# A change to a kernel

A Trainium2 kernel in raw Bass. Each change is traced through the code before it is run; then its result is given, and at the end why.

## The inputs

From the reference program:

~~~python
D_MODEL = 1024
BATCH = 1
SEQ = 512
DEPTH = 2
D_MIX = D_MODEL
N_MIXERS = 4
GROUP_WIDTH = D_MIX // N_MIXERS
N_GROUP_HEADS = 4
HEAD_DIM = GROUP_WIDTH // N_GROUP_HEADS
N_IN_SLICES = 10
D_IN = N_IN_SLICES * GROUP_WIDTH
LRU_CONV = 4
LRU_C = 8.0
HGRN_CHUNK = 64
POOL_WINDOWS = (2, 4, 8, 16)
SCONV_WIDTH = 3
D_FF = 2816
N_EXPERTS = 8
TOP_K = 2
D_FF_EXPERT = 3584
ROW_BLOCK = 128
NORM_EPS = 1e-6
HEAD_NORM_EPS = 1e-5
N_DENSE = (DEPTH + 1) // 2
N_MOE = DEPTH // 2
kernel_name = 'hybrid_lru_hgrn2_pool_sconv_moe'
F32 = jnp.float32
_drawn_inputs = setup_inputs
def setup_inputs(seed: int = 0) -> dict:
    key = jax.random.key(seed)
    ks = jax.random.split(key, 32)
    def nrm(k, shape, fan_in):
        return jax.random.normal(k, shape, F32) * (fan_in ** -0.5)
    u = jax.random.uniform(ks[9], (DEPTH, GROUP_WIDTH), F32, minval=0.9, maxval=0.999)
    a0 = u ** (1.0 / LRU_C)
    lru_lambda = jnp.log(a0) - jnp.log1p(-a0)
    return {
        'x': jax.random.normal(ks[0], (BATCH, SEQ, D_MODEL), F32),
        'w_in': nrm(ks[1], (DEPTH, D_MODEL, D_IN), D_MODEL),
        'w_out': nrm(ks[2], (DEPTH, D_MIX, D_MODEL), D_MIX),
        'lru_conv_w': nrm(ks[3], (DEPTH, LRU_CONV, GROUP_WIDTH), LRU_CONV),
        'lru_conv_b': 0.01 * jax.random.normal(ks[4], (DEPTH, GROUP_WIDTH), F32),
        'lru_w_a': nrm(ks[5], (DEPTH, N_GROUP_HEADS, HEAD_DIM, HEAD_DIM), HEAD_DIM),
        'lru_b_a': 0.01 * jax.random.normal(ks[6], (DEPTH, GROUP_WIDTH), F32),
        'lru_w_x': nrm(ks[7], (DEPTH, N_GROUP_HEADS, HEAD_DIM, HEAD_DIM), HEAD_DIM),
        'lru_b_x': 0.01 * jax.random.normal(ks[8], (DEPTH, GROUP_WIDTH), F32),
        'lru_lambda': lru_lambda,
        'hgrn_lower_bounds': 0.1 * jax.random.normal(ks[10], (DEPTH, GROUP_WIDTH), F32),
        'hgrn_norm_g': 1.0 + 0.02 * jax.random.normal(ks[11], (DEPTH, HEAD_DIM), F32),
        'pool_w': nrm(ks[12], (DEPTH, len(POOL_WINDOWS), HEAD_DIM, HEAD_DIM), HEAD_DIM),
        'pool_scale': 1.0 + 0.1 * jax.random.normal(ks[13], (DEPTH, GROUP_WIDTH), F32),
        'sconv_w': nrm(ks[14], (DEPTH, SCONV_WIDTH, GROUP_WIDTH), SCONV_WIDTH),
        'norm_mix_g': 1.0 + 0.02 * jax.random.normal(ks[15], (DEPTH, D_MODEL), F32),
        'norm_ffn_g': 1.0 + 0.02 * jax.random.normal(ks[16], (DEPTH, D_MODEL), F32),
        'ffn_w_gate': nrm(ks[17], (N_DENSE, D_MODEL, D_FF), D_MODEL),
        'ffn_w_up': nrm(ks[18], (N_DENSE, D_MODEL, D_FF), D_MODEL),
        'ffn_w_down': nrm(ks[19], (N_DENSE, D_FF, D_MODEL), D_FF),
        'moe_w_router': nrm(ks[20], (N_MOE, D_MODEL, N_EXPERTS), D_MODEL),
        'moe_w1': nrm(ks[21], (N_MOE, N_EXPERTS, D_MODEL, D_FF_EXPERT), D_MODEL),
        'moe_w3': nrm(ks[22], (N_MOE, N_EXPERTS, D_MODEL, D_FF_EXPERT), D_MODEL),
        'moe_w2': nrm(ks[23], (N_MOE, N_EXPERTS, D_FF_EXPERT, D_MODEL), D_FF_EXPERT),
        'final_norm_g': 1.0 + 0.02 * jax.random.normal(ks[24], (D_MODEL,), F32),
    }
def setup_inputs(seed=0):
    import zlib
    import numpy as np
    out = dict(_drawn_inputs(seed))
    spreads = {}
    factors = {'lru_b_a': 46.381,
     'lru_b_x': 50.467,
     'hgrn_lower_bounds': 4.547,
     'hgrn_norm_g': 3.12,
     'final_norm_g': 8.139}
    for name, (base, spread) in spreads.items():
        noise = np.random.default_rng([zlib.crc32(name.encode()), seed]).standard_normal(out[name].shape)
        drawn = base * np.exp(spread * noise) if base else spread * noise
        out[name] = __import__('jax').numpy.asarray(drawn.astype(out[name].dtype))
    for name, factor in factors.items():
        out[name] = (out[name] * factor).astype(out[name].dtype)
    return out
~~~

## The kernel

This version passes the check below. Parts that the changes do not touch are left out, as marked.

~~~python
from contextlib import ExitStack
import numpy as np
import concourse.bass as bass
from concourse import mybir
F32 = mybir.dt.float32
F32R = mybir.dt.float32r
I32 = mybir.dt.int32
U32 = mybir.dt.uint32
U8 = mybir.dt.uint8
ALU = mybir.AluOpType
ACT = mybir.ActivationFunctionType
AX = mybir.AxisListType
P = 128
D = 1024
KT = D // P
T = 512
NT = T // P
# ... lines 18 to 23 left out
NE = 8
# ... lines 25 to 30 left out
N_IN = len(ORDER)
N_OUT = D // GW
# ... lines 33 to 35 left out
MOE0 = LAYER1 + N_IN + N_OUT
CW = 512
EC = FE // CW
NW = P + 24
IP = 6 * EC
AHEAD = 4
TAIL = NW - P
# ... lines 43 to 48 stand in the diff
COLS = {}
_at = 0
for _name, _n in (("conv_w", 8), ("conv_b", 2), ("b_a", 2), ("b_x", 2), ("lam", 2), ("hlb", 4),
                  ("pool_scale", 2), ("sconv_w", 6), ("ramp", 32), ("norm_g", 256),
                  ("bd_a", 256), ("bd_x", 256), ("bd_p", 256)):
    COLS[_name] = _at
# ... lines 55 to 57 left out
MC_ROW = MC_LIMIT + NE * NT
# ... lines 59 to 62 left out
def build(nc, x, w_in, w_out, w_gate, w_up, w_down, w_router, w1, w3, w2, norm_rows, params, ident,
          masks, moe_const, no_token, token_row, out):
    ctx = ExitStack()
    with ctx:
# ... lines 67 to 78 left out
        def sem(name):
            return ctx.enter_context(nc.semaphore(name))
# ... lines 81 to 114 left out
        mult = sb("mult", full)
# ... lines 116 to 143 left out
        xg = [sb(f"xg{i}", [P, D]) for i in range(2)]
# ... lines 145 to 147 left out
        chosen = at("chosen", [P, 2, T], F32R, xg0)
# ... lines 149 to 160 left out
        token_at = mcon[:, 0:T]
        wr = sb("wr", [P, KT, NE])
        idx = sb("idx", [P, MAX_BLOCKS + 1], U32)
        col = sb("col", [P, 2], U32)
        colf = sb("colf", [P, 2])
        slots = sb("slots", [P, NT, 2], U32)
        tokens = sb("tokens", [P, NT], U32)
        items = sb("items", [1, 64], I32)
        rt = sb("rt", [P, 20, NT * NE])
        assert base[0] <= nc.sbuf_usable_end
        ps = ctx.enter_context(nc.psum_tensor("ps", [P, 8, 512], F32))
# ... lines 172 to 177 left out
        w_hi_done = sem("w_hi_done")
        w_hi_half = sem("w_hi_half")
        w_lo_done = sem("w_lo_done")
        w_used = sem("w_used")
# ... lines 182 to 269 left out
        xt_tr = sem("xt_tr")
        xt_hi_done = sem("xt_hi_done")
        xt_lo_done = sem("xt_lo_done")
        gate_ps = sem("gate_ps")
        up_ps = sem("up_ps")
# ... lines 275 to 284 left out
        y_ps = sem("y_ps")
        ya_ready = sem("ya_ready")
        y_added = sem("y_added")
        yt_tr = sem("yt_tr")
        item_out = sem("item_out")
        y_stored = sem("y_stored")
        yacc_free = sem("yacc_free")
        mult_zeroed = sem("mult_zeroed")
        y_zeroed = sem("y_zeroed")
# ... lines 294 to 303 stand in the diff
        spread_done = sem("spread_done")
        out_stored = [sem(f"out_stored{i}") for i in range(2)]
        read_done = {FG: e_ready, Q: qf_ready, V: v_ready, A_X: ax_read, O_G: og_ready, A_G: ag_ready,
                     "gate": gates_ready, SC: sc_ready, SX: sx_read, SB: sb_read, PL: pl_read}
        def f32(ap):
            return ap.bitcast(F32)
# ... lines 310 to 313 left out
        def output_done(eng, layer, key):
# ... lines 315 to 319 left out
            else:
                eng.wait_ge(w_used, layer * LAYER1 + ORDER.index(s) + 1)
# ... lines 322 to 328 left out
        def raw6(p):
            return raw[:, (MOE0 + p) % 3, :] if p % 6 < 3 else raw2[:, p % 6 - 3, :]
        def raw3(slot, k=KT):
            return raw[:, slot, :].rearrange("p (k n) -> p k n", k=k)
        block = ctx.enter_context(nc.Block())
        @block.sync
        def _(sp):
            for i in range(NT):
                sp.dma_start(h[:, i, :], x[0, i * P:(i + 1) * P, :]).then_inc(x_loaded[i], 16)
                if i == 1:
                    sp.dma_start(grow, norm_rows[0].partition_broadcast(P)).then_inc(grow_first, 16)
            def load(n, src, k=KT):
                if n >= 3:
                    sp.wait_ge(w_lo_done, n - 2)
# ... lines 343 to 345 left out
            for layer in range(DEPTH):
# ... lines 347 to 356 left out
                if layer == 0:
                    with sp.Fori(0, DC) as c:
                        for j in range(3):
                            n = DENSE0 + j
                            sp.wait_ge(w_lo_done, c * 3 + (n - 2))
# ... lines 362 to 370 left out
            def expert(n, e, first=False):
                def load_piece(p, c_, which):
                    kind, half = which
                    at_, slot = n * IP + p, p_static[0] % 6
                    if first and p_static[0] < 3:
                        sp.wait_ge(w_lo_done, MOE0 + p_static[0] - 2)
                    elif first and p_static[0] == 3:
                        sp.wait_ge(logits_turned, 1)
                    else:
                        sp.wait_ge(w_lo_done, at_ + (MOE0 - 5))
# ... lines 381 to 404 left out
            n_items = sp.value_load(items[0:1, 32:33], min_val=2, max_val=MAX_ITEMS)
            with sp.Fori(1, n_items) as n:
                expert(n, sp.value_load(items[0:1, bass.ds(n, 1)], min_val=0, max_val=NE - 1))
            for j in range(AHEAD):
                sp.wait_ge(w_lo_done, n_items * IP + (MOE0 + j - 5))
# ... lines 410 to 417 left out
        def _(pool):
# ... lines 419 to 427 left out
            pool.dma_start(grow, norm_rows[1].partition_broadcast(P)).then_inc(grow_loaded, 16)
            pool.wait_ge(w_used, DENSE0)
# ... lines 430 to 437 left out
            pool.dma_start(grow, norm_rows[2].partition_broadcast(P)).then_inc(grow_loaded, 16)
            pool.wait_ge(ds_done, 2)
            pool.dma_start(grow, norm_rows[3].partition_broadcast(P)).then_inc(grow_loaded, 16)
            pool.wait_ge(w_used, MOE0)
# ... lines 442 to 456 left out
            pool.dma_start(idx[:, :], by_block, allow_slow_non_contiguous=True).then_inc(idx_loaded, 16)
# ... lines 458 to 462 left out
            n_items = pool.value_load(items[0:1, 32:33], min_val=2, max_val=MAX_ITEMS)
            def gather(n, block, b):
                n_rows = (P, TAIL)[b]
                pool.tensor_copy(col[0:n_rows, b:b + 1], idx[0:n_rows, bass.ds(block + b, 1)]).then_inc(col_ready, 1)
                pool.wait_ge(col_ready, n * 2 + (b + 1))
                pool.nop(nofuse=True)
                pool.indirect_dma_start(xg[b][0:n_rows, :], None, hn_dram,
                                        bass.IndirectOffsetOnAxis(ap=col[0:n_rows, b:b + 1], axis=0)) \
                    .then_inc(xg_loaded[b], 16)
            with pool.Fori(0, n_items - 1) as n:
                pool.memset(yacc[:, :, :], 0.0).then_inc(yacc_free, 1)
                pool.memset(yturned[:, :, :], 0.0).then_inc(yacc_free, 1)
                block = pool.value_load(items[0:1, bass.ds(n + 17, 1)], min_val=0, max_val=MAX_BLOCKS - 1)
                for b in range(2):
                    pool.wait_ge(xt_tr, n * 2 + (b + 1))
                    gather(n, block, b)
                block = pool.value_load(items[0:1, bass.ds(n + 16, 1)], min_val=0, max_val=MAX_BLOCKS - 1)
                pool.wait_ge(item_out, n * 4 + 8)
                pool.nop(nofuse=True)
                pool.dma_start(y_dram[bass.ds(block * P, P), :], yacc[:, 0, :]).then_inc(y_stored, 16)
                pool.dma_start(y_dram[bass.ds(block * P + P, TAIL), :], yacc[0:TAIL, 1, :]).then_inc(y_stored, 16)
                pool.wait_ge(y_stored, n * 32 + 32)
                pool.nop(nofuse=True)
# ... lines 486 to 498 stand in the diff
                    if i:
                        pool.wait_ge(early_added, 2 * (i - 1) + j + 1)
                        pool.nop(nofuse=True)
# ... lines 502 to 522 stand in the diff
        def _(pe):
            def mm3(o_, lhi, llo, rhi, rlo, start, stop):
                pe.matmul(o_, lhi, rhi, start=start, stop=False)
                pe.matmul(o_, lhi, rlo, start=False, stop=False)
                return pe.matmul(o_, llo, rhi, start=False, stop=stop)
            def whi(n, k=KT):
                return w_his[:, n % 3, :].rearrange("p (k n) -> p k n", k=k)
            def wlo(n, k=KT):
                return w_los[:, n % 3, :].rearrange("p (k n) -> p k n", k=k)
            def spin(o_, n):
                for _ in range(n):
                    pe.transpose(o_, idt[:, :], idt[:, :])
            def norm_transposes(m):
                for i in range(NT):
                    if i >= 2 and m:
                        spin(ps[:, 0, i * P:(i + 1) * P], 4 * i - 5)
# ... lines 539 to 547 left out
            def project(layer, i):
                s, n = ORDER[i], layer * LAYER1 + i
                pe.wait_ge(*((w_lo_done, n + 1) if n else (first_lo, 1)))
                for u in range(2):
# ... lines 552 to 560 left out
                    else:
                        for k in range(KT):
                            if i == 0 and u == 0:
                                pe.wait_ge(in_lo, (2 * layer) * KT + k + 1)
                                if n == 0 and k == KT // 2:
                                    pe.wait_ge(w_lo_done, 1)
# ... lines 567 to 569 left out
                    last.then_inc((half_done, w_used)[u], 1)
# ... lines 571 to 601 left out
            def output(layer, j, tiles, ks, stop=False):
                n = layer * LAYER1 + N_IN + j
                for tt in tiles:
# ... lines 605 to 609 left out
                    if stop:
                        last.then_inc(w_used if tt == NT - 1 else out_done, 1)
            def o_of(hd, c):
                return ps[:, (7, 4)[hd % 2], c * P + (hd // 2) * HD:c * P + (hd // 2 + 1) * HD]
            def hgrn_tail(layer):
                first = layer * LAYER1 + N_IN
                pe.wait_ge(pl_read, 2 * (layer + 1))
                pe.wait_ge(w_lo_done, first + 1)
# ... lines 618 to 627 left out
                pe.wait_ge(w_lo_done, first + 2)
# ... lines 629 to 659 left out
                pe.wait_ge(w_lo_done, first + 3)
# ... lines 661 to 675 left out
                pe.wait_ge(w_lo_done, first + 4)
                output(layer, 3, range(NT), LRU_SCONV + POOLED + HGRN, stop=True)
            def dense_chunk(c):
                for j in range(2):
                    n = DENSE0 + j
                    pe.wait_ge(w_lo_done, c * 3 + (n + 1))
                    for ft in range(2):
# ... lines 683 to 688 left out
                        last.then_inc((gu_done, w_used)[ft], 1)
                n = DENSE0 + 2
                pe.wait_ge(w_lo_done, c * 3 + (n + 1))
                for pair in range(2):
                    for ft in range(2):
                        if pair == 0:
                            pe.wait_ge(hid_lo_ready, c * 2 + (ft + 1))
                        for t in range(2):
# ... lines 697 to 704 left out
                            if ft == 1:
                                last.then_inc(w_used if tt == NT - 1 else down_done, 1)
# ... lines 707 to 740 left out
            slot_hi = [w_his[:, (MOE0 + j) % 3, :] for j in range(3)] + [w_hi2[:, j, :] for j in range(3)]
            slot_lo = [w_los[:, (MOE0 + j) % 3, :] for j in range(3)] + [w_lo2[:, j, :] for j in range(3)]
            def up(b, kind, half, p, c_at, release):
                pe.wait_ge(w_lo_done, c_at + (MOE0 + p + 1))
# ... lines 745 to 750 left out
                if release:
                    last.then_inc(w_used, 1)
                elif half == 1:
                    last.then_inc((gate_ps, up_ps)[kind], 1)
# ... lines 755 to 761 left out
            def down(b, half, q, p, c_at, step, release):
# ... lines 763 to 769 left out
                for f in range(4):
                    if f % 2 == 0 and half == 0:
                        pe.wait_ge(w_lo_done, c_at + (MOE0 + p + f // 2 + 1))
# ... lines 773 to 776 left out
                if release:
                    last.then_inc(w_used, 2)
                else:
                    last.then_inc(y_ps, step)
# ... lines 781 to 792 left out
            def item_one(n):
# ... lines 794 to 816 left out
                pe.sem_inc(up_ps, EC)
# ... lines 818 to 820 left out
            def turned_up(kind, f, p, c_at):
                bank = 4 * kind + f
                for k in range(KT):
                    hi_ = slot_hi[(p + k // 4) % 6].rearrange("p (k n) -> p k n", k=4)
                    lo_ = slot_lo[(p + k // 4) % 6].rearrange("p (k n) -> p k n", k=4)
                    if f == 0 and k % 4 == 0:
                        pe.wait_ge(w_lo_done, c_at + (MOE0 + p + k // 4 + 1))
# ... lines 828 to 831 left out
                if f == 1:
                    last.then_inc((gate_ps, up_ps)[kind], 1)
                elif f == 3:
                    last.then_inc(w_used, 2)
            def turned_down(d, p, c_at):
                bank = (4 + d) % 8
                for f in range(4):
                    if d == 0 and f % 2 == 0:
                        pe.wait_ge(w_lo_done, c_at + (MOE0 + p + f // 2 + 1))
# ... lines 841 to 846 left out
                if d == KT - 1:
                    last.then_inc(w_used, 2)
                elif d % 2:
                    last.then_inc(y_ps, 1)
# ... lines 851 to 890 left out
            spin(ps[:, 7, 0:P], 13)
# ... lines 892 to 898 left out
            spin(ps[:, 7, 0:P], 14)
            turned_next = pe.alloc_register("pe_turned_next")
            pe.wait_ge(items_ready, 1)
            n_items = pe.value_load(items[0:1, 32:33], min_val=2, max_val=MAX_ITEMS)
            pe.reg_load(turned_next, items[0:1, 48:49])
            with pe.Fori(0, n_items) as n:
                with pe.If(pe.snap(turned_next, min_val=0, max_val=1) > 0):
# ... lines 906 to 912 stand in the diff
                for half in range(2):
                    s_ = slice(half * 512, (half + 1) * 512)
                    if i == 0:
                        pe.wait_ge(last_lo_done, half + 1)
                    pe.matmul(ps[:, 2 * i + half, :], chosen[:, 0, to], last_hi[0][:, s_], start=True, stop=False)
                    pe.matmul(ps[:, 2 * i + half, :], chosen[:, 0, to], last_lo[0][:, s_], start=False, stop=False)
                for half in range(2):
# ... lines 920 to 922 left out
                    pe.matmul(ps[:, 2 * i + half, :], chosen[0:TAIL, 1, to], last_hi[1][0:TAIL, s_],
                              start=False, stop=False)
                    last = pe.matmul(ps[:, 2 * i + half, :], chosen[0:TAIL, 1, to], last_lo[1][0:TAIL, s_],
                                     start=False, stop=True)
                last.then_inc(spread_done, 1)
        @block.scalar
        def _(act):
            chain = [0]
            def link(ins):
                chain[0] += 1
                ins.then_inc(act_chain, 1)
                act.wait_ge(act_chain, chain[0])
            def round_piece(n):
                act.wait_ge(raw_loaded[n % 3], 16 * (n // 3 + 1))
                if n >= 3:
                    act.wait_ge(w_used, n - 2)
                act.activation(w_his[:, n % 3, :], raw[:, n % 3, :], ACT.Copy).then_inc(w_hi_done, 1)
# ... lines 940 to 955 left out
            def norm_evac(m):
                act.wait_ge(tr_done, 4 * (m + 1))
                for k in range(KT):
                    if m == 0 and k == KT // 2:
                        act.wait_ge(raw_loaded[0], 16)
                        act.activation(w_his[:, 0, PIECE // 2:PIECE], raw[:, 0, PIECE // 2:PIECE], ACT.Copy) \
                            .then_inc(w_hi_done, 1)
# ... lines 963 to 970 left out
            def mixers(layer):
# ... lines 972 to 1026 left out
                act.wait_ge(w_used, first + N_IN)
# ... lines 1028 to 1052 left out
            with act.Fori(0, DC) as c:
                def round_next(j):
                    n = DENSE0 + 3 + j
                    act.wait_ge(raw_loaded[n % 3], c * 16 + 16 * (n // 3 + 1))
                    act.wait_ge(w_used, c * 3 + (n - 2))
                    act.activation(w_his[:, n % 3, :], raw[:, n % 3, :], ACT.Copy).then_inc(w_hi_done, 1)
                round_next(-1)
                for ft in range(2):
                    if ft == 0:
                        act.wait_ge(gu_done, c * 2 + 1)
                    else:
                        act.wait_ge(w_used, c * 3 + (DENSE0 + 1))
# ... lines 1065 to 1073 left out
            slot_hi = [w_his[:, (MOE0 + j) % 3, :] for j in range(3)] + [w_hi2[:, j, :] for j in range(3)]
            def round_ahead(p, at_):
# ... lines 1076 to 1078 left out
                act.wait_ge(w_used, MOE0 if at_ is None else at_.pieces + (MOE0 + p - 5))
                act.activation(slot_hi[p % 6][:, 0:half], raw6(p)[:, 0:half], ACT.Copy).then_inc(w_hi_half, 1)
                act.wait_ge(piece_late[p % 6], landed)
                act.activation(slot_hi[p % 6][:, half:PIECE], raw6(p)[:, half:PIECE], ACT.Copy).then_inc(w_hi_done, 1)
            def silu_block(b, step):
                act.activation(gate_e, ps[:, 2 * b, :], ACT.Silu).then_inc(se_ready, step)
            def turned(b, q, step):
                act.wait_ge(t_done, q * 2 + (b + 1))
                act.activation(ht[:, :, 0, :], ps[:, 4, :].rearrange("p (f t) -> p f t", t=P), ACT.Copy) \
                    .then_inc(ht_hi_done, step)
            def turned_rows(b, n):
                act.wait_ge(xt_tr, n * 2 + (b + 1))
                if b == 0:
                    x_ = ps[:, 0:2, :].rearrange("p a (k t) -> p (a k) t", t=P)
                else:
                    x_ = ps[:, 2, 0:KT * TAIL].rearrange("p (k t) -> p k t", t=TAIL)
                act.activation(xt[:, :, 0, b * P:b * P + (P, TAIL)[b]], x_, ACT.Copy).then_inc(xt_hi_done, 1)
# ... lines 1096 to 1104 left out
            def gate_turned(q, pair):
                b = 2 * pair
                act.activation(gate_n[:, b:b + 2, :], ps[:, b:b + 2, 0:NW], ACT.Copy).then_inc(ga_ready, 1)
            def silu_turned(q, pair):
                act.wait_ge(gs_ready, q * 2 + (pair + 1))
                act.activation(gate_n[:, 2 * pair:2 * pair + 2, :], gate_n[:, 2 * pair:2 * pair + 2, :], ACT.Silu) \
                    .then_inc(se_ready, 1)
            def hidden_turned(q, at_, p):
                act.wait_ge(he_ready, q * 2 + 2)
                act.wait_ge(w_used, at_.pieces + (MOE0 + p))
                act.activation(ht_n[:, :, 0, :], hid_n, ACT.Copy).then_inc(ht_hi_done, 2)
# ... lines 1116 to 1118 left out
            act.activation(rt[:, 9, 4:8], rt[:, 9, 4:8], ACT.Exp).then_inc(par_act, 1)
# ... lines 1120 to 1125 left out
            n_items = act.value_load(items[0:1, 32:33], min_val=2, max_val=MAX_ITEMS)
            def item_one(n):
# ... lines 1128 to 1131 left out
                act.wait_ge(w_used, start_.pieces + (MOE0 + 2))
# ... lines 1133 to 1135 left out
                with act.Fori(0, EC - 1) as c:
# ... lines 1137 to 1140 left out
                    act.wait_ge(w_used, at_.pieces + (MOE0 + 6))
# ... lines 1142 to 1149 left out
            def item_turned(n):
# ... lines 1151 to 1156 left out
                act.wait_ge(w_used, start_.pieces + (MOE0 + 2))
# ... lines 1158 to 1163 left out
                with act.Fori(0, EC - 1) as c:
# ... lines 1165 to 1169 left out
                    act.wait_ge(w_used, at_.pieces + (MOE0 + 6))
# ... lines 1171 to 1180 left out
                act.wait_ge(yacc_free, n * 2 + 2)
# ... lines 1182 to 1186 left out
            with act.Fori(0, n_items) as n:
                turned_form = act.value_load(items[0:1, bass.ds(n + 48, 1)], min_val=0, max_val=1)
# ... lines 1189 to 1200 left out
        def _(dve):
            chain = [0]
            def link(ins):
                chain[0] += 1
                ins.then_inc(dve_chain, 1)
                dve.wait_ge(dve_chain, chain[0])
            def rest_piece(n):
                dve.wait_ge(w_hi_done, n + 1)
                dve.tensor_tensor(w_los[:, n % 3, :], raw[:, n % 3, :], f32(w_his[:, n % 3, :]), ALU.subtract) \
                    .then_inc(w_lo_done, 1)
# ... lines 1211 to 1239 left out
            def norm_evac(m):
                for k in range(KT):
                    if m == 0 and k == KT // 2:
                        dve.wait_ge(w_hi_done, 1)
                        dve.tensor_tensor(w_los[:, 0, PIECE // 2:PIECE], raw[:, 0, PIECE // 2:PIECE],
                                          f32(w_his[:, 0, PIECE // 2:PIECE]), ALU.subtract).then_inc(w_lo_done, 1)
# ... lines 1246 to 1251 left out
            def coefficients(layer):
# ... lines 1253 to 1261 left out
                dve.tensor_tensor(tmp[:, 4:6], lb1, tmp[:, 8:10], ALU.subtract).then_inc(par_dve, 1)
# ... lines 1263 to 1290 left out
            def level_exponents(layer, lv):
# ... lines 1292 to 1296 left out
                dve.tensor_tensor(e_right, right, mid, ALU.subtract).then_inc(ex_ready, 1)
# ... lines 1298 to 1319 left out
            def mixers(layer):
                first = layer * LAYER1
                if layer == 0:
                    norm(0)
                    dve.wait_ge(first_hi, 1)
                    dve.tensor_tensor(w_los[:, 0, 0:PIECE // 2], raw[:, 0, 0:PIECE // 2],
                                      f32(w_his[:, 0, 0:PIECE // 2]), ALU.subtract).then_inc(first_lo, 1)
# ... lines 1327 to 1349 left out
                for i in range(1, N_IN):
# ... lines 1351 to 1360 left out
                    if i == 8:
                        dve.wait_ge(xs_ready, LEVELS * (layer + 1))
                        last = decay[:, :, :].rearrange("p c (n t) -> p (c n) t", t=P)
                        dve.tensor_tensor(ex[1].rearrange("p c (n t) -> p (c n) t", t=P),
                                          last[:, :, P - 1:P].broadcast_to([P, CT * NT, P]), last,
                                          ALU.subtract).then_inc(gl_ready, 1)
# ... lines 1367 to 1501 left out
                for half in range(2):
                    s_ = slice(half * 512, (half + 1) * 512)
                    for tt in range(NT):
                        if tt < NT - 1:
                            dve.wait_ge(out_done, 3 * (4 * layer + 2 * half + 1) + tt + 1)
                        else:
                            dve.wait_ge(w_used, first + N_IN + 2 * half + 2)
# ... lines 1509 to 1526 left out
            def dense_chunk(c, last=False):
                def rest_next(j):
                    n = DENSE0 + 3 + j
                    dve.wait_ge(w_hi_done, c * 3 + (n + 1))
                    dve.tensor_tensor(w_los[:, n % 3, :], raw[:, n % 3, :], f32(w_his[:, n % 3, :]), ALU.subtract) \
                        .then_inc(w_lo_done, 1)
                rest_next(-1)
                for ft in range(2):
# ... lines 1535 to 1537 left out
                    else:
                        dve.wait_ge(w_used, c * 3 + (DENSE0 + 2))
# ... lines 1540 to 1545 left out
                for tt in range(NT):
# ... lines 1547 to 1553 left out
                    else:
                        dve.wait_ge(w_used, c * 3 + (DENSE0 + 3))
# ... lines 1556 to 1571 left out
            dve.tensor_tensor(wr_lo[:, :, :], wr[:, :, :], f32(wr_hi[:, :, :]), ALU.subtract).then_inc(wr_split, 1)
            norm_evac(3)
            dve.wait_ge(logits_turned, 1)
            dve.tensor_copy(fold[0:NE, :], ps[0:NE, 0, :]).then_inc(logits_copied, 1)
# ... lines 1576 to 1595 left out
            dve.tensor_tensor(rt[:, CH, :], rt[:, OH1, :], rt[:, OH2, :], ALU.add).then_inc(route_ready, 1)
            dve.tensor_tensor(rt[:, 9, 4:8], m2, m1, ALU.subtract).then_inc(route_ready, 1)
            slot_hi = [w_his[:, (MOE0 + j) % 3, :] for j in range(3)] + [w_hi2[:, j, :] for j in range(3)]
            slot_lo = [w_los[:, (MOE0 + j) % 3, :] for j in range(3)] + [w_lo2[:, j, :] for j in range(3)]
            def rest_ahead(p, at_):
                n, half = MOE0 + p, PIECE // 2
                dve.wait_ge(w_hi_half, p + 1 if at_ is None else at_ + (p + 1))
                dve.tensor_tensor(slot_lo[p % 6][:, 0:half], raw6(p)[:, 0:half], f32(slot_hi[p % 6][:, 0:half]),
                                  ALU.subtract)
                dve.wait_ge(w_hi_done, n + 1 if at_ is None else at_ + (n + 1))
                dve.tensor_tensor(slot_lo[p % 6][:, half:PIECE], raw6(p)[:, half:PIECE],
                                  f32(slot_hi[p % 6][:, half:PIECE]), ALU.subtract).then_inc(w_lo_done, 1)
            def picked_rows(j):
# ... lines 1609 to 1614 left out
                else:
                    dve.tensor_tensor(xt[:, 6:8, 1, :], ps[:, 2, 0:2 * NW].rearrange("p (k t) -> p k t", t=NW),
                                      f32(xt[:, 6:8, 0, :]), ALU.subtract).then_inc(xt_lo_done, 1)
# ... lines 1618 to 1635 left out
            for j, oh in enumerate((OH1, OH2)):
                link(dve.tensor_tensor(r3(PROD), r3(SLOT), r3(oh), ALU.mult))
                link(dve.tensor_reduce(rt[:, 16, 4 * j:4 * j + 4], r3(PROD), AX.X, ALU.add))
                link(dve.tensor_copy(slots[:, :, j], rt[:, 16, 4 * j:4 * j + 4]))
            dve.tensor_copy(tokens[:, :], mcon[:, MC_TOK:MC_TOK + NT]).then_inc(slots_ready, 1)
            rest_ahead(1, None)
            w3v = [rtw[0:1, i, :].rearrange("p (n e) -> p n e", e=NE) for i in range(5)]
            def over_n(ap):
                return ap.unsqueeze(1).broadcast_to([1, 16, NE])
            n_row = mcon[0:1, MC_N:MC_N + 128].rearrange("p (n e) -> p n e", e=NE)
            e_row = mcon[0:1, MC_E:MC_E + NE]
            rest_of, turned_e, items_e, items_to = (rt[0:1, 17, 8 * i:8 * i + 8] for i in range(4))
            first_item, shift, last_item = (rt[0:1, 14, 8 * i:8 * i + 8] for i in range(3))
            flags = rt[0:1, 16, 8:24]
            link(dve.scalar_tensor_tensor(rest_of, blocks[0:1], -float(P), cnt[0:1], ALU.mult, ALU.add))
            link(dve.scalar_tensor_tensor(turned_e, rest_of, float(TAIL - P), over[0:1, :, 1], ALU.is_le, ALU.mult))
            link(dve.tensor_tensor(items_e, blocks[0:1], turned_e, ALU.subtract))
            link(dve.tensor_tensor_scan(items_to, items_e, zero_row[0:1], 0.0, ALU.add, ALU.add))
            link(dve.tensor_tensor(first_item, items_to, items_e, ALU.subtract))
            link(dve.tensor_tensor(shift, first_block[0:1], first_item, ALU.subtract))
            link(dve.tensor_scalar(last_item, items_to, -1.0, None, ALU.add))
            link(dve.tensor_tensor(w3v[0], n_row, over_n(first_item), ALU.is_ge))
            link(dve.tensor_tensor(w3v[1], n_row, over_n(items_to), ALU.is_ge))
            link(dve.tensor_tensor(w3v[0], w3v[0], w3v[1], ALU.subtract))
            link(dve.tensor_tensor(w3v[2], w3v[0], over_n(e_row), ALU.mult))
            link(dve.tensor_reduce(rt[0:1, 18, 0:16], w3v[2], AX.X, ALU.add))
            link(dve.tensor_tensor(w3v[1], w3v[0], over_n(shift), ALU.mult))
            link(dve.tensor_reduce(rt[0:1, 18, 16:32], w3v[1], AX.X, ALU.add))
            link(dve.tensor_tensor(rt[0:1, 18, 16:32], rt[0:1, 18, 16:32], n_row[:, :, 0], ALU.add))
            link(dve.tensor_tensor(w3v[3], n_row, over_n(last_item), ALU.is_equal))
            link(dve.tensor_tensor(w3v[3], w3v[3], over_n(turned_e), ALU.mult))
            link(dve.tensor_reduce(flags, w3v[3], AX.X, ALU.add))
# ... lines 1668 to 1673 stand in the diff
            picked_rows(1)
            rest_ahead(2, None)
            rest_ahead(3, None)
            dve.wait_ge(par_act, DEPTH + 1)
            g1, g2 = rt[:, 12, 0:4], rt[:, 12, 4:8]
            link(dve.tensor_scalar(rt[:, 12, 8:12], rt[:, 9, 4:8], 1.0, None, ALU.add))
            link(dve.reciprocal(g1, rt[:, 12, 8:12]))
            link(dve.tensor_tensor(g2, rt[:, 9, 4:8], g1, ALU.mult))
            starts, last_start, in_last = rt[:, 15, 8:16], rt[:, 15, 16:17], rt[:, 15, 20:24]
            g_last = rt[:, 12, 16:20]
            link(dve.scalar_tensor_tensor(starts, blocks, 0.0, first_block, ALU.is_gt, ALU.mult))
            link(dve.tensor_reduce(last_start, starts, AX.X, ALU.max))
            link(dve.tensor_scalar(last_start, last_start, float(P), None, ALU.mult))
# ... lines 1687 to 1693 stand in the diff
                    .then_inc(he_ready, step)
            def turned(b, q, step):
                dve.wait_ge(ht_hi_done, q * 2 + (b + 1))
                dve.tensor_tensor(ht[:, :, 1, :], ps[:, 4, :].rearrange("p (f t) -> p f t", t=P),
                                  f32(ht[:, :, 0, :]), ALU.subtract) \
                    .then_inc(ht_lo_done, step)
            def turned_rows(b, n):
                dve.wait_ge(xt_hi_done, n * 2 + (b + 1))
                if b == 0:
                    x_ = ps[:, 0:2, :].rearrange("p a (k t) -> p (a k) t", t=P)
                else:
                    x_ = ps[:, 2, 0:KT * TAIL].rearrange("p (k t) -> p k t", t=TAIL)
                t_ = slice(b * P, b * P + (P, TAIL)[b])
                dve.tensor_tensor(xt[:, :, 1, t_], x_, f32(xt[:, :, 0, t_]), ALU.subtract).then_inc(xt_lo_done, 1)
            def add(b, half, step):
                bank = ((5, 6), (7, 5))[b][half]
                s_ = slice(half * 512, (half + 1) * 512)
                dve.tensor_tensor(yacc[:, b, s_], yacc[:, b, s_], ps[:, bank, :], ALU.add).then_inc(y_added, step)
            def gate_turned(q, pair):
                dve.wait_ge(ga_ready, q * 2 + (pair + 1))
                b = 2 * pair
                dve.tensor_tensor(gate_n[:, b:b + 2, :], gate_n[:, b:b + 2, :], ps[:, b:b + 2, NW:2 * NW], ALU.add)                     .then_inc(gs_ready, 1)
            def hidden_turned(q, pair):
                b = 2 * pair
                dve.wait_ge(se_ready, q * 2 + (pair + 1))
                dve.tensor_tensor(hid_n[:, b:b + 2, :], gate_n[:, b:b + 2, :], ps[:, 4 + b:6 + b, 0:NW], ALU.mult)                     .then_inc(uv_ready, 1)
                dve.tensor_tensor(gate_n[:, b:b + 2, :], gate_n[:, b:b + 2, :], ps[:, 4 + b:6 + b, NW:2 * NW],
                                  ALU.mult).then_inc(us_ready, 1)
                dve.wait_ge(uv_ready, q * 2 + (pair + 1))
                dve.wait_ge(us_ready, q * 2 + (pair + 1))
                dve.tensor_tensor(hid_n[:, b:b + 2, :], hid_n[:, b:b + 2, :], gate_n[:, b:b + 2, :], ALU.add)                     .then_inc(he_ready, 1)
            def rest_turned(q):
                dve.wait_ge(ht_hi_done, q * 2 + 2)
                dve.tensor_tensor(ht_n[:, :, 1, :], hid_n, f32(ht_n[:, :, 0, :]), ALU.subtract) \
                    .then_inc(ht_lo_done, 2)
            def add_turned(q, pair):
                bank, d = (4 + 2 * pair) % 8, 2 * pair
                dve.tensor_tensor(yturned[:, d:d + 2, :], yturned[:, d:d + 2, :], ps[:, bank:bank + 2, 0:NW],
                                  ALU.add).then_inc(ya_ready, 1)
                dve.wait_ge(ya_ready, q * 4 + (pair + 1))
                dve.tensor_tensor(yturned[:, d:d + 2, :], yturned[:, d:d + 2, :], ps[:, bank:bank + 2, NW:2 * NW],
                                  ALU.add).then_inc(y_added, 1)
            dve.sem_inc(y_added, 4)
            dve.sem_inc(item_out, 4)
            n_items = dve.value_load(items[0:1, 32:33], min_val=2, max_val=MAX_ITEMS)
            def rows_complete(q):
                dve.wait_ge(y_added, q * 4 + 8)
                dve.sem_inc(item_out, 4)
                dve.sem_inc(gs_ready, 2 * EC)
                dve.sem_inc(us_ready, 2 * EC)
# ... lines 1744 to 1749 stand in the diff
                dve.wait_ge(w_used, n * IP + (MOE0 + 4))
                hidden(0, n * EC, 2)
                with dve.Fori(0, EC - 1) as c:
                    q, at_ = n * EC + c, n * IP + c * 6
                    rest_ahead(8, at_)
                    rest_ahead(9, at_)
                    turned(0, q, 2)
                    rest_ahead(10, at_)
                    rest_ahead(11, at_)
                    dve.wait_ge(w_used, at_ + (MOE0 + 8))
                    hidden(0, q + 1, 2)
                    rest_ahead(12, at_)
                    rest_ahead(13, at_)
                    dve.wait_ge(yacc_free, n * 2 + 2)
                    dve.wait_ge(y_ps, q * 3 + 3)
                    add(0, 0, 2)
                    dve.wait_ge(w_used, at_ + (MOE0 + 10))
                    add(0, 1, 2)
                q, at_ = n * EC + (EC - 1), n * IP + 6 * (EC - 1)
                turned(0, q, 2)
                for b in range(2):
                    turned_rows(b, n + 1)
                rest_ahead(8, at_)
                dve.wait_ge(y_ps, q * 3 + 3)
                add(0, 0, 2)
                rest_ahead(9, at_)
                dve.wait_ge(w_used, at_ + (MOE0 + 6))
                add(0, 1, 2)
                rows_complete(q)
            def item_turned(n):
# ... lines 1780 to 1784 left out
                dve.wait_ge(up_ps, n * EC + 1)
                hidden_turned(n * EC, 0)
                rest_ahead(7, n * IP)
                dve.wait_ge(w_used, n * IP + (MOE0 + 4))
                hidden_turned(n * EC, 1)
                rest_turned(n * EC)
                with dve.Fori(0, EC - 1) as c:
                    q, at_ = n * EC + c, n * IP + c * 6
                    rest_ahead(8, at_)
                    gate_turned(q + 1, 0)
                    rest_ahead(9, at_)
                    gate_turned(q + 1, 1)
                    rest_ahead(10, at_)
                    dve.wait_ge(up_ps, q + 2)
                    hidden_turned(q + 1, 0)
                    rest_ahead(11, at_)
                    dve.wait_ge(w_used, at_ + (MOE0 + 8))
                    hidden_turned(q + 1, 1)
                    rest_ahead(12, at_)
                    dve.wait_ge(yacc_free, n * 2 + 2)
                    dve.wait_ge(y_ps, q * 3 + 1)
                    add_turned(q, 0)
                    for pair in (1, 2):
                        dve.wait_ge(y_ps, q * 3 + (pair + 1))
                        add_turned(q, pair)
                    dve.wait_ge(w_used, at_ + (MOE0 + 10))
                    add_turned(q, 3)
                    rest_turned(q + 1)
                    rest_ahead(13, at_)
                q, at_ = n * EC + (EC - 1), n * IP + 6 * (EC - 1)
                for b in range(2):
                    turned_rows(b, n + 1)
                rest_ahead(8, at_)
                for pair in range(3):
                    dve.wait_ge(y_ps, q * 3 + (pair + 1))
                    add_turned(q, pair)
# ... lines 1821 to 1832 stand in the diff
                s_ = slice(half * 512, (half + 1) * 512)
                dve.wait_ge(last_hi_done, half + 1)
                dve.tensor_tensor(last_lo[0][:, s_], yacc[:, 0, s_], f32(last_hi[0][:, s_]), ALU.subtract) \
                    .then_inc(last_lo_done, 1)
# ... lines 1837 to 1843 stand in the diff
                                         g_last[:, i:i + 1], h[:, i, :], ALU.mult, ALU.add).then_inc(h_ready, 1)
            spread(0)
            for i in range(NT):
                if i < NT - 1:
                    spread(i + 1)
                norm_var(4, i)
                norm_row(4, i)
_INS = ["x", "w_in", "w_out", "ffn_w_gate", "ffn_w_up", "ffn_w_down", "moe_w_router", "moe_w1",
        "moe_w3", "moe_w2", "norm_rows", "params", "ident", "masks", "moe_const", "no_token", "token_row"]
def lay_out(inputs):
    a = {k: np.ascontiguousarray(v) for k, v in inputs.items()}
# ... lines 1855 to 1900 left out
    a.update(norm_rows=norm_rows, params=np.stack(packed), ident=np.eye(P, dtype=np.float32), masks=masks,
             moe_const=mc, no_token=np.full(((MAX_BLOCKS + 1) * P, 1), T, np.uint32),
             token_row=np.arange(T, dtype=np.float32)[None, :])
# ... lines 1904 to 1917 left out
~~~

## The check

Each version is built for the chip and then run in the instruction-level simulator with its race detector on. The run must end, and the outputs must be finite and agree with the reference within bounds. A version can fail by a data race, a semaphore race, a deadlock, NaN or inf, wrong values, a read of memory that it has not written, or a refusal by the build. The simulator fills memory that was never written with NaN and refuses most reads of bytes that still belong to an earlier tile.

## Change 1, to the kernel above

~~~diff
--- before.py
+++ after.py
@@ -43,6 +43,7 @@
 MAX_BLOCKS = (2 * T + NE * (P - 1)) // P
 MAX_ITEMS = MAX_BLOCKS
 LEVELS = 8
+SPREAD_SPIN = 24
 LRU_SCONV, POOLED, HGRN = (6, 7, 0, 1), (4, 5), (2, 3)
 RING = [(s, u) for s in ORDER[:6] for u in range(2)] + [("gate", u) for u in range(4)] \
     + [(s, u) for s in ORDER[6:] for u in range(2)]
@@ -294,10 +295,10 @@
         comb_loaded = [sem(f"comb_loaded{i}") for i in range(8)]
         out_rows = sem("out_rows")
         token_rows = sem("token_rows")
+        columns_ready = sem("columns_ready")
         chosen_ready = sem("chosen_ready")
         gates_final = sem("gates_final")
         early_added = sem("early_added")
-        early_scaled = sem("early_scaled")
         tail_ready = sem("tail_ready")
         last_hi_done = sem("last_hi_done")
         last_lo_done = sem("last_lo_done")
@@ -486,13 +487,7 @@
             pool.memset(yacc[:, :, :], 0.0).then_inc(yacc_free, 1)
             pool.memset(yturned[:, :, :], 0.0).then_inc(yacc_free, 1)
             block = pool.value_load(items[0:1, bass.ds(n_items + 15, 1)], min_val=0, max_val=MAX_BLOCKS - 1)
-            pool.dma_start(token_at[:, :], token_row.partition_broadcast(P)).then_inc(token_rows, 16)
-            for b in range(2):
-                pool.tensor_copy(colf[:, b:b + 1], idx[:, bass.ds(block + b, 1)]).then_inc(chosen_ready, 1)
-            pool.wait_ge(chosen_ready, 2)
-            pool.wait_ge(token_rows, 16)
             pool.wait_ge(xt_tr, n_items * 2)
-            pool.wait_ge(gates_final, 1)
             pool.nop(nofuse=True)
             for i in range(NT):
                 for j in range(2):
@@ -502,21 +497,15 @@
                     pool.indirect_dma_start(xg[j][:, :], None, y_dram,
                                             bass.IndirectOffsetOnAxis(ap=slots[:, i, j:j + 1], axis=0)) \
                         .then_inc(comb_loaded[2 * i + j], 16)
-                for j in range(2):
-                    pool.wait_ge(comb_loaded[2 * i + j], 16)
-                    if j:
-                        pool.wait_ge(early_added, 2 * i + 1)
-                    pool.tensor_scalar(xg[j][:, :], xg[j][:, :], rt[:, 12, 4 * j + i:4 * j + i + 1], None, ALU.mult) \
-                        .then_inc(early_scaled, 1)
-                    pool.wait_ge(early_scaled, 2 * i + j + 1)
-                    pool.tensor_tensor(h[:, i, :], xg[j][:, :], h[:, i, :], ALU.add).then_inc(early_added, 1)
+                if i == 0:
+                    pool.dma_start(token_at[:, :], token_row.partition_broadcast(P)).then_inc(token_rows, 16)
+                    for b in range(2):
+                        pool.tensor_copy(colf[:, b:b + 1], idx[:, bass.ds(block + b, 1)]).then_inc(columns_ready, 1)
             pool.wait_ge(early_added, 2 * NT)
-            for b in range(2):
-                pool.tensor_scalar(chosen[:, b, :], token_at[:, :], colf[:, b:b + 1], None, ALU.is_equal) \
-                    .then_inc(chosen_ready, 1)
+            pool.nop(nofuse=True)
             pool.dma_start(growf[:, :], norm_rows[4].partition_broadcast(P)).then_inc(gain_loaded, 16)
             pool.wait_ge(gain_loaded, 16)
-            pool.wait_ge(chosen_ready, 4)
+            pool.wait_ge(chosen_ready, 2)
             for b in range(2):
                 pool.dma_start(token_at[0:1, b * 8:b * 8 + 8], token_row[:, 0:8]).then_inc(xg_loaded[b], 16)
         @block.tensor
@@ -906,7 +895,8 @@
                     item_turned(n)
                 with pe.Else():
                     item_one(n)
-            pe.wait_ge(chosen_ready, 4)
+            spin(ps[:, 0, 0:P], SPREAD_SPIN)
+            pe.wait_ge(chosen_ready, 2)
             pe.wait_ge(tail_ready, 1)
             for i in range(NT):
                 to = slice(i * P, (i + 1) * P)
@@ -1668,6 +1658,7 @@
             link(dve.tensor_scalar(rt[0:1, 18, 16:32], rt[0:1, 18, 16:32], float(MAX_BLOCKS - 1), None, ALU.min))
             link(dve.tensor_copy(items[0:1, 48:64], flags))
             link(dve.tensor_copy(items[0:1, 32:33], items_to[:, NE - 1:NE]))
+            link(dve.tensor_copy(items[0:1, 33:34], last_item[:, NE - 1:NE]))
             dve.tensor_copy(items[0:1, 0:32], rt[0:1, 18, :]).then_inc(items_ready, 1)
             dve.wait_ge(items_ready, 1)
             picked_rows(0)
@@ -1687,7 +1678,7 @@
             link(dve.tensor_scalar(in_last, rt[:, 16, 0:4], last_start, None, ALU.is_ge))
             link(dve.tensor_tensor(g_last, g1, g2, ALU.subtract))
             link(dve.tensor_tensor(g_last, g_last, in_last, ALU.mult))
-            dve.tensor_tensor(g_last, g_last, g2, ALU.add).then_inc(gates_final, 1)
+            link(dve.tensor_tensor(g_last, g_last, g2, ALU.add))
             def hidden(b, q, step):
                 dve.wait_ge(se_ready, q * 2 + (b + 1))
                 dve.tensor_tensor(hid_e, gate_e, ps[:, 2 * b + 1, :], ALU.mult) \
@@ -1744,6 +1735,24 @@
                 dve.sem_inc(uv_ready, 2 * EC)
                 dve.sem_inc(ga_ready, 2 * EC)
                 dve.sem_inc(ya_ready, 4 * EC)
+            def early_add(i):
+                dve.wait_ge(comb_loaded[i], 16)
+                if i % 2:
+                    dve.wait_ge(early_added, i)
+                dve.scalar_tensor_tensor(h[:, i // 2, :], xg[i % 2][:, :], (g1, g2)[i % 2][:, i // 2:i // 2 + 1],
+                                         h[:, i // 2, :], ALU.mult, ALU.add).then_inc(early_added, 1)
+            def none_ahead(p, at_):
+                dve.wait_ge(w_hi_half, at_ + (p + 1))
+                dve.wait_ge(w_hi_done, at_ + (MOE0 + p + 1))
+                dve.tensor_tensor(slot_lo[p % 6][:, 0:NE], raw6(p)[:, 0:NE], f32(slot_hi[p % 6][:, 0:NE]),
+                                  ALU.subtract).then_inc(w_lo_done, 1)
+            def build_chosen():
+                dve.wait_ge(early_added, 2 * NT)
+                dve.wait_ge(token_rows, 16)
+                dve.wait_ge(columns_ready, 2)
+                for b in range(2):
+                    dve.tensor_scalar(chosen[:, b, :], token_at[:, :], colf[:, b:b + 1], None, ALU.is_equal) \
+                        .then_inc(chosen_ready, 1)
             def item_one(n):
                 for p in range(4, 8):
                     rest_ahead(p, n * IP)
@@ -1821,12 +1830,108 @@
                 dve.wait_ge(w_used, at_ + (MOE0 + 6))
                 add_turned(q, 3)
                 rest_ahead(9, at_)
-            with dve.Fori(0, n_items) as n:
+            def item_one_last(n):
+                for p in range(4, 8):
+                    rest_ahead(p, n * IP)
+                dve.wait_ge(w_used, n * IP + (MOE0 + 4))
+                hidden(0, n * EC, 2)
+                for c in range(EC - 1):
+                    q, at_ = n * EC + c, n * IP + c * 6
+                    rest_ahead(8, at_)
+                    rest_ahead(9, at_)
+                    if 1 <= c <= NT:
+                        early_add(2 * (c - 1) + 0)
+                    turned(0, q, 2)
+                    rest_ahead(10, at_)
+                    rest_ahead(11, at_)
+                    if 1 <= c <= NT:
+                        early_add(2 * (c - 1) + 1)
+                    if c == EC - 2:
+                        build_chosen()
+                    dve.wait_ge(w_used, at_ + (MOE0 + 8))
+                    hidden(0, q + 1, 2)
+                    (rest_ahead if c < EC - 2 else none_ahead)(12, at_)
+                    (rest_ahead if c < EC - 2 else none_ahead)(13, at_)
+                    dve.wait_ge(yacc_free, n * 2 + 2)
+                    dve.wait_ge(y_ps, q * 3 + 3)
+                    add(0, 0, 2)
+                    dve.wait_ge(w_used, at_ + (MOE0 + 10))
+                    add(0, 1, 2)
+                q, at_ = n * EC + (EC - 1), n * IP + 6 * (EC - 1)
+                turned(0, q, 2)
+                for b in range(2):
+                    turned_rows(b, n + 1)
+                none_ahead(8, at_)
+                dve.wait_ge(y_ps, q * 3 + 3)
+                add(0, 0, 2)
+                none_ahead(9, at_)
+                dve.wait_ge(w_used, at_ + (MOE0 + 6))
+                add(0, 1, 2)
+                rows_complete(q)
+            def item_turned_last(n):
+                rest_ahead(4, n * IP)
+                gate_turned(n * EC, 0)
+                rest_ahead(5, n * IP)
+                gate_turned(n * EC, 1)
+                rest_ahead(6, n * IP)
+                dve.wait_ge(up_ps, n * EC + 1)
+                hidden_turned(n * EC, 0)
+                rest_ahead(7, n * IP)
+                dve.wait_ge(w_used, n * IP + (MOE0 + 4))
+                hidden_turned(n * EC, 1)
+                rest_turned(n * EC)
+                for c in range(EC - 1):
+                    q, at_ = n * EC + c, n * IP + c * 6
+                    rest_ahead(8, at_)
+                    gate_turned(q + 1, 0)
+                    rest_ahead(9, at_)
+                    if 1 <= c <= NT:
+                        early_add(2 * (c - 1) + 0)
+                    gate_turned(q + 1, 1)
+                    rest_ahead(10, at_)
+                    dve.wait_ge(up_ps, q + 2)
+                    hidden_turned(q + 1, 0)
+                    rest_ahead(11, at_)
+                    if 1 <= c <= NT:
+                        early_add(2 * (c - 1) + 1)
+                    if c == EC - 2:
+                        build_chosen()
+                    dve.wait_ge(w_used, at_ + (MOE0 + 8))
+                    hidden_turned(q + 1, 1)
+                    (rest_ahead if c < EC - 2 else none_ahead)(12, at_)
+                    dve.wait_ge(yacc_free, n * 2 + 2)
+                    dve.wait_ge(y_ps, q * 3 + 1)
+                    add_turned(q, 0)
+                    for pair in (1, 2):
+                        dve.wait_ge(y_ps, q * 3 + (pair + 1))
+                        add_turned(q, pair)
+                    dve.wait_ge(w_used, at_ + (MOE0 + 10))
+                    add_turned(q, 3)
+                    rest_turned(q + 1)
+                    (rest_ahead if c < EC - 2 else none_ahead)(13, at_)
+                q, at_ = n * EC + (EC - 1), n * IP + 6 * (EC - 1)
+                for b in range(2):
+                    turned_rows(b, n + 1)
+                none_ahead(8, at_)
+                for pair in range(3):
+                    dve.wait_ge(y_ps, q * 3 + (pair + 1))
+                    add_turned(q, pair)
+                dve.wait_ge(w_used, at_ + (MOE0 + 6))
+                add_turned(q, 3)
+                none_ahead(9, at_)
+            n_last = dve.value_load(items[0:1, 33:34], min_val=1, max_val=MAX_ITEMS - 1)
+            with dve.Fori(0, n_last) as n:
                 turned_form = dve.value_load(items[0:1, bass.ds(n + 48, 1)], min_val=0, max_val=1)
                 with dve.If(turned_form > 0):
                     item_turned(n)
                 with dve.Else():
                     item_one(n)
+            with dve.Fori(n_last, n_items) as n:
+                turned_form = dve.value_load(items[0:1, bass.ds(n + 48, 1)], min_val=0, max_val=1)
+                with dve.If(turned_form > 0):
+                    item_turned_last(n)
+                with dve.Else():
+                    item_one_last(n)
             dve.wait_ge(item_out, n_items * 4 + 4)
             dve.sem_inc(tail_ready, 1)
             for half in range(2):
@@ -1837,7 +1942,6 @@
             dve.wait_ge(last_hi_done, 3)
             dve.tensor_tensor(last_lo[1][0:TAIL, :], yacc[0:TAIL, 1, :], f32(last_hi[1][0:TAIL, :]), ALU.subtract) \
                 .then_inc(last_lo_done, 1)
-            dve.wait_ge(early_added, 2 * NT)
             def spread(i):
                 dve.wait_ge(spread_done, i + 1)
                 dve.scalar_tensor_tensor(h[:, i, :], ps[:, 2 * i:2 * i + 2, :].rearrange("p a d -> p (a d)"),
~~~

### Trace

1. Hunks in order.
- a. New `SPREAD_SPIN = 24`.
- b. Semaphore `columns_ready` added, `early_scaled` removed; `gates_final` stays declared.
- c. Pool tail: the `token_at` DMA and `colf` copies leave the head, with the waits on `chosen_ready` 2, `token_rows` 16 and `gates_final` 1.
- d. Pool: the scale and add into `h` go; the `token_at` DMA and `colf` copies come after the i=0 gathers; `chosen` is no longer built here; the last wait becomes `chosen_ready` 2.
- e. PE: `spin(ps[:, 0, 0:P], SPREAD_SPIN)` after the item loop; `chosen_ready` 4 becomes 2.
- f. DVE writes `items[0:1, 33:34]` from `last_item`.
- g. The `g_last` add becomes a `link`.
- h. New DVE `early_add`, `none_ahead`, `build_chosen`.
- i. New `item_one_last`, `item_turned_last`; the DVE loop is split at `n_last`.
- j. `dve.wait_ge(early_added, 2 * NT)` before `spread` is removed.

2. Constants. T=512, NT=4, EC=3584/512=7, IP=42, TAIL=24, MAX_ITEMS=(1024+1016)//128=15. The inner loop runs c=0..5. `early_add` runs for c=1..4, giving i=0..7. `build_chosen` runs at c=EC-2=5.

3. Is `n_last` right and written? `last_item = items_to - 1`, so element 7 is n_items-1, in 1..14 for n_items in 2..15, inside the declared bounds. The copy is linked and precedes the increment of `items_ready`, which DVE itself waits on. The second loop runs once, with n=n_items-1. The third `link` shifts the `dve_chain` counts in Python, and no `link` stands in the new loop bodies. `items` is [1, 64]; column 33 lies outside 0:32, 32 and 48:64.

4. Do the early adds deadlock? Pool waits on `xt_tr >= n_items*2`. Pool's loop gathers for n=0..n_items-2, with trip n waiting `xt_tr >= n*2+b+1` first. DVE's `turned_rows(b, n+1)` at the end of item n pairs with `xt_tr` (n+1)*2+b+1. So n_items*2 is reached at the end of item n_items-2, and the last item needs no early add for it. The final dummy transposes wait for `xg_loaded`, which pool raises after `chosen_ready >= 2`. DVE raises that at c=5, before its `turned_rows(b, n+1)`. Pool's chain: gathers i=0 (comb 0, 1), then `early_added >= 1` before gather 2, `>= 2` before gather 3, up to `>= 6` before gather 7. `early_add(i)` needs `comb_loaded[i]` only from gathers that depend on `early_added` <= i-1. No cycle forms. `yacc_free` comes from the memsets issued before all this.

5. Ordering on `xg` and `h`. Gather (i, j) overwrites `xg[j]` after `early_added >= 2(i-1)+j+1`, the increment of the add that read it. For odd i, `wait_ge(early_added, i)` orders the read of `h[:, i//2]` after the even add. Even adds touch a new slice. `g1`, `g2` were linked long before; fp32 pointer scalars in SBUF, both tensor inputs from partition 0: legal. `early_added` has a single incrementing engine, in order.

6. `chosen` aliases `xg0`: 2×512×4 = 4096 bytes, the size of `xg[0]`. `build_chosen` waits `early_added >= 8`, so the last read of `xg[0]` (i=6) and gather 6 are complete. `colf` is covered by `columns_ready >= 2`, the full count. `token_at` by `token_rows >= 16`. PE reads after `chosen_ready >= 2`, both DVE writes. Pool's dummy writes to `token_at[0:1, 0:16]` follow the same wait, so DVE's reads are done.

7. `token_at = mcon[:, 0:T]` is overwritten later than before, not earlier. The earlier readers of `mcon` on DVE precede `items_ready` or the item loop, and the DMA now follows `xt_tr >= n_items*2` as well. `colf` reads `idx`, a different tile from `col`.

8. Removed `gates_final` wait. It ordered pool's scalar reads of `rt[:, 12]`, which are gone. The gathers read `slots`, written before `slots_ready`; pool's waits on that are left out. `growf` still follows `early_added >= 8`. The removed DVE wait is implied by the same wait inside `build_chosen`.

9. `none_ahead` counts. Both waits and the one `w_lo_done` increment match `rest_ahead`. At c=5, p=12, 13 are pieces n*42+42 and +43; the tail p=8, 9 at at_=n*42+36 are +44, +45. These are the four AHEAD pieces after the last item, slots 0..3. Columns 0:8 of `raw6` and `slot_hi` are read after `w_hi_half` and `w_hi_done`. `slot_lo` columns 0:8 were last read by PE for piece -6, ordered through ACT's `w_used` wait in `round_ahead`. The rest of `slot_lo` is stale but written; pieces +36..+41, the last that PE uses, still get `rest_ahead` (c=4 p=12, 13; c=5 p=8..11).

10. Who else uses bank 0 when the new spin writes it? After its item loop PE issues 24 transposes into `ps[:, 0, 0:P]` with no wait ahead of them; the waits on `chosen_ready` and `tail_ready` come after. The final `turned_rows(0, n+1)` on ACT and DVE reads `ps[:, 0:2, :]` after `xt_tr`. In `item_one_last`, DVE does `turned(0)`, `turned_rows`, then `add` from banks 5, 6. PE's last down matmuls into 5, 6 wait on `ht_lo_done` and `w_lo_done`; no printed line has them wait on `xt_lo_done`. PE's item tail is left out, so a wait there is neither shown nor excluded.

11. The turned form. `turned_down(d)` uses `bank = (4 + d) % 8`: d=0..3 write banks 4..7, d=4..7 write banks 0..3. d=1, 3, 5 raise `y_ps`; d=7 raises `w_used` by 2. DVE's pair 2 is `bank = (4+4) % 8 = 0`, reading `ps[:, 0:2, 0:NW]` then `NW:2*NW`, after `y_ps >= q*3+3` from d=5. PE then issues d=6, 7 into banks 2, 3; the spin, after the item loop, writes bank 0, columns 0:128, inside 0:152. A wait of PE on DVE's `y_added` increment for this pair would order that write after the reads. `tail_ready` carries this order (`item_out >= n_items*4+4`), and it is waited on after the spin. If PE's item ends with the row-turning that raises `yt_tr`, that part would wait on `y_added`, but then ACT or DVE read those turned rows out of PSUM after PE's last instruction; the banks for that are left out.

12. Consequence. The Trainium skill, page "PSUM — Partial Sum Buffer", states that two engines on one bank and quadrant at once collide, even at disjoint columns, and that guards go by bank. The earlier spins printed use bank 7 or sit inside a waited sequence. The first spread matmul, which writes bank 0 with i=0, stood behind `tail_ready` in the passing code; the new writes to the same bank stand ahead of it. Among printed lines nothing orders the spin against the bank 0 readers of steps 10 and 11.

13. Weighing. Counts, aliases and operands in steps 3 to 9 close, and no deadlock appears. The one open access is the spin into bank 0 ahead of `pe.wait_ge(tail_ready, 1)`, against DVE's last reads of `ps[:, 0:2]`. A wait in PE's omitted item tail could close it, which keeps a pass possible. The forecast is a data race on PSUM bank 0, met at the end of the last item.

Verdict before the run: it fails with a data race (chance of passing: 42 in 100).

### Result

The version failed with a data race.

~~~text
PsumBankConflict: PSUM bank conflict (core 0): PE WRITE(ps) and the earlier Activation READ(ps) both use PSUM bank 0, partitions 0-31, and nothing orders them: the earlier instruction is Activation instruction #1165 and engine PE is only synchronized with Activation instructions through #1164.
Prior Instruction I-5446 : ACT Activation wait:S[xt_tr]>=R[Activation_tmp_5443] out=[dt.float32r@xt_83_set:[[2432, 128], [304, 8], [1, 128]]] in=[dt.float32@ps_set:[[4096, 128], [1, 1024]], 0, 1, 0] func=ActivationFunctionType.Copy  update:S[xt_hi_done]++1
Current Instruction I-4607 :  PE Matmult out=[dt.float32@ps_set:[[4096, 128], [1, 128]]] in=[dt.float32@idt_53_set:[[128, 128], [1, 128]], dt.float32@idt_53_set:[[128, 128], [1, 128]]] start_tensor_calc=True stop_tensor_calc=True is_transpose=True tile_size=(128, 128) tile_position=(0, 0) 
~~~

## Trying a fix

Step 10 found this: Activation #1165 is ACT's `turned_rows(0, n+1)` reading `ps[:, 0:2, :]`; the PE write is the spin, synchronized only through #1164. The spin needs the order that `tail_ready` carries, through DVE's `xt_hi_done` wait; after that wait it still precedes the `last_lo_done` wait.

~~~diff
--- before.py
+++ after.py
@@ -896,7 +896,7 @@
                 with pe.Else():
                     item_one(n)
-            spin(ps[:, 0, 0:P], SPREAD_SPIN)
             pe.wait_ge(chosen_ready, 2)
             pe.wait_ge(tail_ready, 1)
+            spin(ps[:, 0, 0:P], SPREAD_SPIN)
             for i in range(NT):
                 to = slice(i * P, (i + 1) * P)
~~~

DVE raises `tail_ready` after its last `turned_rows`, itself behind `xt_hi_done`, and after waits on its own later compute increments (`y_added` in `rows_complete`, `ya_ready` in `add_turned`), so the ACT and DVE reads of bank 0 precede the spin. The spin then precedes PE's own matmuls into that bank. No count changes, and no raiser of `tail_ready` waits on the spin. A left-out ACT read of bank 0 after `item_out`, or a fault in the new last-item code that the first conflict hid, remains possible; a pass is likelier. Chance of passing: 80 in 100.

The patched version passed the check.

The run confirms that ordering the spin behind `tail_ready` ends the conflict on bank 0; it was not run on a chip. The patch cures the fault. It gives up the overlap of the transposes with the wait for `tail_ready`, since they now start only after the last item's output is complete. Waits on `xt_hi_done` and `xt_lo_done` would be an earlier place for `item_one`, but the second count rests on left-out lines.

## Why change 1 failed

The rule that decides the case comes from the message and agrees with the Trainium skill, page "PSUM — Partial Sum Buffer": two engines on one bank and quadrant must be ordered by a semaphore. An overlap on a chip ends with status 1004 and mostly wrong reads, so the hazard is real there (not run).

Before the change, PE's first write to bank 0 after the item loop was the spread matmul, which stood behind `tail_ready`.

The trace in hindsight. Step 10 decided it: it set the unwaited spin against `turned_rows(0, n+1)`. Step 13 narrowed this to "DVE's last reads"; the message names ACT's read.

Step 3's "The third `link`" is loose: the new copy is the third that writes `items` but the fourth `link` printed in its hunk, and the change adds two.

Step 10's wait "on `ht_lo_done`" and step 4's wait for `xg_loaded` rested on left-out lines. The result settles that PE's omitted tail did not order ACT's read in this run.

Step 11's possible second fault, pair 2 on bank 0, is not reported by the message. The patch puts the spin behind that pair too: DVE issues the pair before it raises `tail_ready`, and step 11 itself notes that `tail_ready` carries the order. That the pair has also completed by then follows from the `ya_ready` wait in DVE's `add_turned(q, 3)`, since the increment it waits for is on a later DVE compute instruction.

To carry over. When filler transposes are added on PE ahead of an existing wait, list the last ACT and DVE accesses, reads and writes, of the target PSUM bank in each branch of the preceding loop. Check that a wait PE has already passed covers every one.
